# A change to a kernel

A Trainium2 kernel in raw Bass. Each change is traced through the code before it is run; then its result is given, and at the end why.

## The inputs

From the reference program:

~~~python
D_MODEL = 1024
BATCH = 1
SEQ = 512
DEPTH = 1
F32 = jnp.float32
EPS = 1e-6
MEM_LEN = 256
GRID_W = 64
CONV_W = 3
ML_HEADS = 4
ML_HEAD_DIM = 128
ML_WIDTH = ML_HEADS * ML_HEAD_DIM
ML_CHUNK = 64
NA_HEADS = 8
NA_HEAD_DIM = 64
NA_WIDTH = NA_HEADS * NA_HEAD_DIM
NA_WIN_ROWS_MAX = 8
NA_WIN_COLS = 16
XA_HEADS = 4
XA_HEAD_DIM = 128
XA_WIDTH = XA_HEADS * XA_HEAD_DIM
N_BRANCHES = 3
D_FF = 2816
IN_SPLITS = (ML_WIDTH, ML_WIDTH, ML_WIDTH, ML_WIDTH, 4 * ML_HEADS, 3 * NA_WIDTH, XA_WIDTH, N_BRANCHES * D_MODEL)
IN_WIDTH = sum(IN_SPLITS)
NEG_INIT = -1e30
DEPTH_2 = 2
N_A = DEPTH_2 // 2
N_B = DEPTH_2 - N_A
N_HEADS = 16
HEAD_DIM = D_MODEL // N_HEADS
Q_BLOCK = 128
_drawn_inputs = setup_inputs
def setup_inputs(seed=0):
    out = dict(first_inputs(seed))
    for name, value in second_inputs(seed + 1).items():
        if name != "x":
            out[name + "_2"] = value
    return out
def setup_inputs(seed=0):
    import zlib
    import numpy as np
    out = dict(_drawn_inputs(seed))
    spreads = {}
    factors = {'b_ml_igate': 8.0,
     'b_ml_conv': 7.156,
     'ml_norm_g': 2.826,
     'na_rpb': 5.397,
     'mem_norm_g': 8.0,
     'b_merge_gate': 8.0,
     'b_ffn_conv': 4.186,
     'attn_norm_2': 3.394,
     'ffn_norm_2': 5.395,
     'kv_norm_2': 28.728,
     'k_norm_2': 32.707,
     'q_norm_2': 27.253}
    for name, (base, spread) in spreads.items():
        noise = np.random.default_rng([zlib.crc32(name.encode()), seed]).standard_normal(out[name].shape)
        drawn = base * np.exp(spread * noise) if base else spread * noise
        out[name] = __import__('jax').numpy.asarray(drawn.astype(out[name].dtype))
    for name, factor in factors.items():
        out[name] = (out[name] * factor).astype(out[name].dtype)
    return out
~~~

## The kernel

This version passes the check below. Parts that the changes do not touch are left out, as marked.

~~~python
import numpy as np
import concourse.bass as bass
from concourse import mybir
F32 = mybir.dt.float32
F32R = mybir.dt.float32r
ALU = mybir.AluOpType
ACT = mybir.ActivationFunctionType
AX = mybir.AxisListType
P = 128
D = 1024
KB = D // P
S = 512
TB = S // P
M = 256
MB = M // P
# ... lines 16 to 18 left out
UW = KB * P
EPS = 1e-6
NEG = -1e30
ML_H, XA_H, FA_PAIRS, NA_PAIRS = 4, 4, 8, 4
# ... lines 23 to 31 left out
COL, NCOL = {}, 0
for _n, _w in _COLS:
    COL[_n] = NCOL
    NCOL += _w
SLOTS = []
for _n in range(4):
    SLOTS.append((("memk", _n), None))
for _n in range(4):
    SLOTS.append((("memv", _n), None))
for _n in range(4):
    SLOTS.append((("xq", _n), None))
for _j, _un in enumerate((("naq", 0), ("nak", 0), ("nav", 0), ("gate", 0), None, None, None, None)):
    SLOTS.append((_un, ("xa", _j // 4, _j % 4)))
for _p in range(3):
    for _s, _un in enumerate((("naq", _p + 1), ("nak", _p + 1), ("nav", _p + 1), None)):
# ... lines 47 to 57 stand in the diff
BIAS_AFTER = {("naq", 0): 0, ("naq", 1): 1, ("naq", 3): 2, ("mlq", 0): 3}
STEPS = [s for _, s in SLOTS if s is not None and s[0] in ("xa", "na")]
# ... lines 60 to 96 stand in the diff
    def fixed(name, shape, dt=F32):
        t = nc.alloc_sbuf_tensor_at(name, shape, dt, offset=top[0])
# ... lines 99 to 103 left out
    X = fixed("X", [P, KB, S])
    XH = fixed("XH", [P, KB, S], F32R)
    XL = fixed("XL", [P, KB, S], F32R)
    RAW = fixed("RAW", [P, NSLOT, UW])
    WH = fixed("WH", [P, NSLOT, UW], F32R)
    WL = fixed("WL", [P, NSLOT, UW], F32R)
    R = fixed("R", [P, S])
    RM = fixed("RM", [P, M])
    SS = fixed("SS", [P, S])
    SQ = fixed("SQ", [P, S])
    TA = fixed("TA", [P, S])
    TC = fixed("TC", [P, S])
    TD = fixed("TD", [P, S])
    TE = fixed("TE", [P, S])
    ONES = fixed("ONES", [P, P])
    BLK = fixed("BLK", [P, P])
    IDN = fixed("IDN", [P, P])
    LO = fixed("LO", [P, P])
    UP = fixed("UP", [P, P])
    PAR = fixed("PAR", [P, NCOL])
    HB = fixed("HB", [P, 24])
    UT = fixed("UT", [P, TB, 64])
    EPSC = fixed("EPSC", [P, 2])
    GE = fixed("GE", [P, KB])
# ... lines 128 to 133 left out
    def at(name, kib, shape, dt=F32):
        n = 4
        for d in shape[1:]:
            n *= d
        assert kib * 1024 + n <= 91 * 1024
        return nc.alloc_sbuf_tensor_at(name, shape, dt, offset=zone + int(kib * 1024))
    NM = at("NM", 90, [P, 2, P])
    Y = at("Y", 0, [P, 12, S])
    MEMT = at("MEMT", 0, [P, KB, M])
    SX = at("SX", 24, [P, 2, S])
    PT = at("PT", 28, [P, 2, S])
    PB = at("PB", 32, [P, 3, S])
    ZERO = at("ZERO", 32, [P, M])
    GU = at("GU", 34, [64, 2, S])
    Q = at("Q", 38, [P, 2, S])
    K = at("K", 42, [P, 2, S])
    V = at("V", 46, [P, 2, TB, P])
    SO = at("SO", 50, [P, 2, S])
    XQ = at("XQ", 38, [P, 4, S])
    MK = at("MK", 46, [P, 4, M])
    MV = at("MV", 50, [P, MB, 4 * P])
    GT = at("GT", 54, [64, 4, S])
    UE = at("UE", 54, [P, ML_H, 4, S])
    MH = at("MH", 62, [P, KB, M], F32R)
    ML = at("ML", 70, [P, KB, M], F32R)
    QN = at("QN", 62, [P, 2, S])
# ... lines 160 to 166 stand in the diff
    GL = at("GL", 72, [P, KB, S], F32R)
# ... lines 168 to 173 left out
    FV = at("FV", 40, [P, 2, TB, P])
    FG = at("FG", 44, [P, 2, S])
    FX = at("FX", 48, [P, 2, S])
    FP = at("FP", 52, [P, 2, S])
    CB = at("CB", 56, [P, 2, 2, S])
    FY = at("FY", 64, [P, KB, S])
# ... lines 180 to 185 stand in the diff
    TRB = bank[4:6]
    OB = bank[6:8]
    NB = bank[7]
    gates_d = nc.dram_tensor("gates_scratch", [2, 64, S], F32, kind="Internal").ap()
    fc_d = nc.dram_tensor("forget_scratch", [16, S], F32, kind="Internal").ap()
    sem = nc.alloc_semaphore
    raw_full = [sem(f"raw_full{s}") for s in range(NSLOT)]
# ... lines 193 to 199 stand in the diff
    epi_done, half_act, v_src, v_ready = sem("epi_done"), sem("half_act"), sem("v_src"), sem("v_ready")
    extra_full = sem("extra_full")
    s_full, s_read, mx_ready, p_exp, p_ready = (sem(n) for n in ("s_full", "s_read", "mx_ready", "p_exp", "p_ready"))
    t_full, t_out, pv_done, o_free = sem("t_full"), sem("t_out"), sem("pv_done"), sem("o_free")
    bias_in = [sem("bias_in0"), sem("bias_in1")]
    bias_ready = sem("bias_ready")
    gate_dve, gate_act, gates_out, ue_in = sem("gate_dve"), sem("gate_act"), sem("gates_out"), sem("ue_in")
    e_arg, e_ready, ms_full, ms_read, mp_ready, mpv_done, nd_free = (
        sem(n) for n in ("e_arg", "e_ready", "ms_full", "ms_read", "mp_ready", "mpv_done", "nd_free"))
    h_ready, h_sq, h_sum, h_rs, y_arg, y_done = (sem(n) for n in ("h_ready", "h_sq", "h_sum", "h_rs", "y_arg", "y_done"))
    yh_ready, y_ready = sem("yh_ready"), sem("y_ready")
    mg_arg, mg_act, mrg, mrg_hi, mrg_lo = (sem(n) for n in ("mg_arg", "mg_act", "mrg", "mrg_hi", "mrg_lo"))
    conv_ready, glu_ready, ff_ready, ffh_ready, ffl_ready = (
        sem(n) for n in ("conv_ready", "glu_ready", "ff_ready", "ffh_ready", "ffl_ready"))
# ... lines 214 to 219 left out
        sem(n) for n in ("fs_full", "fs_read", "fmx", "fp_exp", "fp_ready", "ft_full", "ft_out", "fpv", "fo_free",
                         "fy"))
    oh_ready, ol_ready = sem("oh_ready"), sem("ol_ready")
    out_done = sem("out_done")
    def col(name, n=0, rows=slice(0, P)):
        return PAR[rows, bass.ds(COL[name] + n, 1)]
    def blk(t, n):
        return t[:, bass.ds(n, 1), :].rearrange("p o s -> p (o s)")
# ... lines 228 to 230 left out
    def _(sp):
        def load(u0, j, i, per, src, width):
            s = (u0 + j) % NSLOT
            if u0 + j >= NSLOT:
                sp.wait_ge(lo_ready, i * per + (u0 + j - NSLOT + 1))
            sp.dma_start(RAW[:, s, 0:width], src).then_inc(raw_full[s], 16)
# ... lines 237 to 240 left out
        def stream_down(name, w):
            with sp.Fori(0, 2) as i:
                for j in range(12):
                    k0 = sum(DOWN_KC[:j % 3]) * P
# ... lines 245 to 256 stand in the diff
                    sp.wait_ge(unit_done, 8)
                if p >= 2:
                    sp.wait_ge(s_read, 2 * (SIDX[("na", p - 2, 3)] + 1))
                sp.dma_start(BN[:, p % 2, :, :, :], A["rpb"][p, :, :, :, :]).then_inc(bias_in[p % 2], 16)
            heads = {("mlq", 1): (0,), ("mlq", 2): (1, 2, 3)}.get(UNITS[u], ())
            if heads:
# ... lines 263 to 265 left out
                else:
                    sp.wait_ge(o_free, 2 + 4)
                for h in heads:
# ... lines 269 to 281 stand in the diff
        stream_down("down0", A["w_down0"])
# ... lines 283 to 287 left out
        for p in range(FA_PAIRS + 1):
# ... lines 289 to 295 stand in the diff
                    if pp >= 2:
                        sp.wait_ge(fs_read, 8 * (pp - 1))
# ... lines 298 to 308 left out
    def _(pool):
        def lo(u0, j, i, per):
            s = (u0 + j) % NSLOT
            pool.wait_ge(hi_ready, i * per + (u0 + j + 1))
            nc.gpsimd.tensor_tensor(WL[:, s, :], RAW[:, s, :], WH[:, s, :].bitcast(F32), ALU.subtract)\
                .then_inc(lo_ready, 1)
        def los(name, iters, per):
            with pool.Fori(0, iters) as i:
                for j in range(per):
                    lo(U[name], j, i, per)
# ... lines 319 to 338 left out
        for u in range(NATT):
            lo(0, u, 0, 0)
            if UNITS[u] in BIAS_AFTER:
# ... lines 342 to 349 left out
                for half in range(2):
                    r = BN[64 * half:64 * half + 64, p % 2, :, :, :].rearrange("p a m j -> p (a m) j")
                    high = r[:, :, 16:64]
                    nc.gpsimd.affine_select(out=high, in_=high, compare_op=ALU.is_ge, fill=NEG, base=7 - 16,
# ... lines 354 to 360 stand in the diff
        los("ain", 6, 4)
# ... lines 362 to 370 left out
    def _(act):
        A_ = nc.scalar.activation
        def hi(u0, j, i, per):
            if not isinstance(i, int) or u0 + j + i * per < NUNITS:
                s = (u0 + j) % NSLOT
                act.wait_ge(raw_full[s], i * (16 * per // NSLOT) + 16 * ((u0 + j) // NSLOT + 1))
                if u0 + j >= NSLOT:
# ... lines 378 to 418 stand in the diff
                for j in range(2):
# ... lines 420 to 428 left out
            if st and st[0] in ("ml", "end") and st[1] >= 1:
                h = st[1] - 1
                if st[2] == 2:
                    act.wait_ge(h_ready, h + 1)
# ... lines 433 to 455 stand in the diff
                act.dma_start(gates_d[0, :, :], GU[:, 0, :]).then_inc(gates_out, 16)
                act.dma_start(gates_d[1, :, :], GU[:, 1, :]).then_inc(gates_out, 16)
            if st and st[0] in ("xa", "na"):
                g = SIDX[st]
                nk = M if st[0] == "xa" else S
                for j in range(2):
# ... lines 462 to 464 left out
                    A_(PT[:, j, 0:nk], TRB[j][:, 0:nk], ACT.Copy).then_inc(t_out, 1)
        for n in range(12):
            act.wait_ge(y_ready, n + 1)
# ... lines 468 to 484 stand in the diff
                    if not (at_end and j + AHEAD >= per):
# ... lines 486 to 499 left out
            else:
                with act.Fori(0, iters) as i:
# ... lines 502 to 507 stand in the diff
                    act.drain()
# ... lines 509 to 546 left out
        for p in range(FA_PAIRS + 1):
            for s in range(4):
# ... lines 549 to 566 left out
                if p == 0 and s == 0:
                    act.wait_ge(fgate_dve, 1)
                    A_(FC[:, 2, :], FC[:, 2, :], ACT.Abs)
                    act.drain()
# ... lines 571 to 577 stand in the diff
                    act.wait_ge(f_g, p + 1)
                    A_(TE[:], TC[:], ACT.Exp, scale=-1.0).then_inc(f_th, 1)
# ... lines 580 to 597 left out
    @block.vector
# ... lines 599 to 606 stand in the diff
        v.memset(SS[:], 0.0)
# ... lines 608 to 613 stand in the diff
        v.tensor_tensor(GE[:], fin, fin, ALU.mult)
# ... lines 615 to 626 stand in the diff
                v.tensor_tensor(out_, b[:, 0:in1.shape[1]], in1, ALU.mult).then_inc(lin_free, 1)
# ... lines 628 to 630 left out
        def conv3(c, taps, n, bias, off):
# ... lines 632 to 638 left out
            for k in range(3):
# ... lines 640 to 646 left out
                else:
                    last = v.scalar_tensor_tensor(out=TC[:, 0:S - d], in0=c[:, d:S], scalar=w[k],
# ... lines 649 to 659 stand in the diff
                if m % 4 == 0:
# ... lines 661 to 669 stand in the diff
                nk = M if st[0] == "xa" else S
# ... lines 671 to 717 left out
            if st and st[0] in ("ml", "end") and st[1] >= 1:
# ... lines 719 to 727 stand in the diff
                    v.tensor_tensor(FI[:, 1, :], bank[7][:], FI[:, 1, :], ALU.max)
                    v.tensor_copy(TE[:], bank[4][:])
                    v.tensor_copy(SS[:], bank[6][:]).then_inc(nd_free, 1)
# ... lines 731 to 733 left out
                if s == 2:
                    v.reciprocal(FI[:, 1, :], FI[:, 1, :])
                    dve.drain()
                    v.tensor_tensor(FI[:, 0, :], FI[:, 0, :], TE[:], ALU.mult)
# ... lines 738 to 753 stand in the diff
                trs = [e[0] for e in EXTRA[t]]
                if "tr" in trs:
                    dve.wait_ge(extra_full, extras + trs.index("tr") + 1)
# ... lines 757 to 764 left out
                elif kind in ("memv", "nav", "mlv"):
# ... lines 766 to 772 stand in the diff
                    v.tensor_scalar(GT[:, 0, :], TA[0:64, :], col("gb", 0, slice(0, 64)), None, ALU.add)
                    v.tensor_scalar(TA[64:128, :], TA[64:128, :], col("gb", 0, slice(64, 128)), None, ALU.add)
# ... lines 775 to 797 stand in the diff
                    c = n if kind == "mlq" else 4 + n
                    conv3(TA, ("mlc0", "mlc1", "mlc2"), c, "mlb", -1).then_inc(half_act, 1)
                    halfs += 1
# ... lines 801 to 859 stand in the diff
                v.memset(TC[:], 0.0)
# ... lines 861 to 905 left out
                    v.tensor_tensor(dst[:], LB[(O["ain"] + j) % 2][:], SS[:], ALU.mult).then_inc(lin_free, 1)
# ... lines 907 to 944 left out
        for p in range(FA_PAIRS + 1):
            o0 = O["fa"] + FA_L * p
            for s in range(4):
# ... lines 948 to 968 left out
                if p < FA_PAIRS:
# ... lines 970 to 981 left out
                    dve.wait_ge(unit_done, U["fa"] + 4 * p + s + 1)
                    b = LB[(o0 + (0, 2, 4, 6)[s]) % 2]
# ... lines 984 to 990 stand in the diff
                            v.tensor_tensor_scan(FC[:, 1, :], TE[0:16, :], FC[:, 0, :], 0.0, ALU.mult, ALU.add)\
# ... lines 992 to 1014 left out
    def _(pe):
        mm = nc.tensor.matmul
        def unit(u0, j, i, per, kc, xh, xl, k0, dst, start=True, stop=True, width=S, ready=None, before_last=None):
            s = (u0 + j) % NSLOT
            pe.wait_ge(lo_ready, i * per + (u0 + j + 1))
            for k in range(kc):
                if before_last and k == kc - 1:
                    before_last()
                if ready:
                    pe.wait_ge(ready[0], ready[1] + k + 1)
                w = slice(k * P, (k + 1) * P)
                a, b = xh[:, k0 + k, 0:width], xl[:, k0 + k, 0:width]
                mm(dst[:, 0:width], WH[:, s, w], a, start=start and k == 0, stop=False)
                mm(dst[:, 0:width], WH[:, s, w], b, start=False, stop=False)
                last = mm(dst[:, 0:width], WL[:, s, w], a, start=False, stop=stop and k == kc - 1)
            last.then_inc(unit_done, 1)
        def norm(name, src, width, total):
            pe.wait_ge(split_ready, total)
            if NORM[name]:
                pe.wait_ge(r_ready, NORM[name])
            if name == "down0":
                mm(bank[6][:], ONES[:], TC[:], start=True, stop=True).then_inc(fin_sum, 1)
# ... lines 1037 to 1044 stand in the diff
        def products(st):
            kind, p, s = st
# ... lines 1047 to 1081 left out
        for t, (un, st) in enumerate(SLOTS):
# ... lines 1083 to 1109 left out
                    .then_inc(ms_full, 1)
            if before and before[0] in ("xa", "na"):
# ... lines 1112 to 1131 stand in the diff
                                                   IDN[0:64, 0:64])
                else:
                    pe.wait_ge(v_src, VEV[e[1:]] + 1)
# ... lines 1135 to 1138 left out
            if st and st[0] in ("xa", "na"):
                for j in range(2):
                    pe.wait_ge(p_ready, 2 * g + j + 1)
                    if g >= 1:
                        pe.wait_ge(t_out, 2 * g + j - 1)
# ... lines 1144 to 1161 stand in the diff
                    pe.wait_ge(lin_free, i * per + (O[name] + j + 1))
# ... lines 1163 to 1258 left out
def _units(w):
    k, n = w.shape
    return np.ascontiguousarray(w.reshape(k // P, P, n // P, P).transpose(2, 1, 0, 3).reshape(n // P, P, k))
def _cols(v):
    return np.asarray(v).reshape(-1, P).T
def kernel(**inp):
# ... lines 1265 to 1267 left out
    w_in = g["w_in"][0]
    c_ml, c_g, c_na, c_xa, c_mg = 0, 2048, 2064, 3600, 4112
    ml = [_units(w_in[:, c_ml + 512 * k:c_ml + 512 * (k + 1)]) for k in range(4)]
    na = [_units(w_in[:, c_na + 512 * k:c_na + 512 * (k + 1)]) for k in range(3)]
    xq = _units(w_in[:, c_xa:c_xa + 512])
# ... lines 1273 to 1276 left out
    for q, (src, b) in enumerate(((0, bi[0]), (2, bi[1]), (1, bf[0]), (3, bf[1]))):
        wg[:, 32 * q:32 * q + 4] = w_in[:, c_g + 4 * src:c_g + 4 * src + 4]
# ... lines 1279 to 1286 stand in the diff
    def pairs(w, parts):
# ... lines 1288 to 1334 left out
~~~

## The check

Each version is built for the chip and then run in the instruction-level simulator with its race detector on. The run must end, and the outputs must be finite and agree with the reference within bounds. A version can fail by a data race, a semaphore race, a deadlock, NaN or inf, wrong values, a read of memory that it has not written, or a refusal by the build. The simulator fills memory that was never written with NaN and refuses most reads of bytes that still belong to an earlier tile.

## Change 1, to the kernel above

~~~diff
--- before.py
+++ after.py
@@ -47,11 +47,11 @@
         SLOTS.append((_un, ("na", _p, _s)))
 for _s, _un in enumerate(("mlq", "mlk", "mlv", "mlo")):
     SLOTS.append(((_un, 0), ("na", 3, _s)))
-for _h in range(4):
+for _h in range(3):
     for _s, _un in enumerate(("mlq", "mlk", "mlv", "mlo")):
-        SLOTS.append(((_un, _h + 1) if _h < 3 else None, ("ml", _h, _s)))
-for _s in range(4):
-    SLOTS.append((None, ("end", 4, _s)))
+        SLOTS.append(((_un, _h + 1), ("ml", _h, _s)))
+for _q in range(8):
+    SLOTS.append((("mg", _q) if _q < 6 else None, ("ml", 3, _q) if _q < 4 else ("end", 4, _q - 4)))
 UNITS = [u for u, _ in SLOTS if u is not None]
 UIDX = {u: n for n, u in enumerate(UNITS)}
 NATT = len(UNITS)
@@ -60,37 +60,40 @@
 SIDX = {s: n for n, s in enumerate(STEPS)}
 LEV = {}
 VEV = {}
-EXTRA = []
+PRE, EXTRA = [], []
+GATE_T = SLOTS.index((("gate", 0), ("xa", 0, 3)))
 _prev = None
 for _t, (_un, _st) in enumerate(SLOTS):
-    if _un is not None:
-        LEV[_un] = len(LEV)
+    _pre = [("hn", _st[1] - 1)] if _st and _st[0] in ("ml", "end") and _st[1] >= 1 and _st[2] == 3 else []
     _ex = []
-    if _prev is not None and _prev[0] in ("memv", "nav", "mlv", "gate"):
+    if _prev is not None and _prev[0] in ("memv", "nav", "mlv"):
         _ex.append(("tr",) + _prev)
-    if _st is not None and _st[0] in ("ml", "end") and _st[1] >= 1 and _st[2] == 2:
-        _ex.append(("hn", _st[1] - 1))
-    for _e in _ex:
+    if _t == GATE_T + 4:
+        _ex.append(("tr", "gate", 0))
+    for _e in _pre + ([_un] if _un else []) + _ex:
         LEV[_e] = len(LEV)
         if _e[0] == "tr":
             VEV[_e[1:]] = len(VEV)
+    PRE.append(_pre)
     EXTRA.append(_ex)
     _prev = _un
 NL1 = len(LEV)
 U, O = {}, {}
 _u, _o = NATT, NL1
-for _n, _nu, _no in (("merge", 48, 48), ("out", 8, 8), ("up0", 44, 44), ("down0", 24, 8), ("ain", 24, 24),
+for _n, _nu, _no in (("merge", 42, 42), ("out", 8, 8), ("up0", 44, 44), ("down0", 24, 8), ("ain", 24, 24),
                      ("aout", 8, 8), ("up1", 44, 44), ("down1", 24, 8), ("f", 1, 1), ("fa", 32, 0)):
     U[_n], O[_n] = _u, _o
     _u, _o = _u + _nu, _o + _no
+UM, OM = U["merge"] - 6, O["merge"] - 6
 FA_L = 7
 _o = O["fa"] + FA_L * FA_PAIRS
 for _n, _nu, _no in (("bout", 8, 8), ("up2", 44, 44), ("down2", 24, 8)):
     U[_n], O[_n] = _u, _o
     _u, _o = _u + _nu, _o + _no
 NUNITS = _u
-SPL = {"x": 0, "mem": 8, "out": 16, "down0": 24, "aout": 32, "down1": 40, "bout": 48}
-NORM = {"x": 0, "mem": 1, "out": 2, "down0": 3, "aout": 4, "down1": 5, "bout": 6}
+HALF = ("mlq", "mlk", "mlo", "mg")
+SPL = {"mem": 0, "x": 8, "out": 16, "down0": 24, "aout": 32, "down1": 40, "bout": 48}
+NORM = {"mem": 0, "x": 1, "out": 2, "down0": 3, "aout": 4, "down1": 5, "bout": 6}
 def two_blocks(nc, A, out):
     base = (nc.sbuf_base + 63) // 64 * 64
     top = [base]
@@ -160,7 +163,8 @@
     KN = at("KN", 66, [P, 2, S])
     VN = at("VN", 70, [P, 2, TB, P])
     BN = at("BN", 74, [P, 2, 2, 14, GRID])
-    FI = at("FI", 86, [P, 2, S])
+    FI = at("FI", 54, [P, 2, S])
+    EG = at("EG", 76, [P, 6, S])
     YH = at("YH", 24, [P, 12, S], F32R)
     YL = at("YL", 48, [P, 12, S], F32R)
     GH = at("GH", 0, [P, KB, S], F32R)
@@ -180,6 +184,7 @@
     FC = at("FC", 80, [16, 3, S])
     NMR = at("NMR", 86, [P, 2, P], F32R)
     IDR = at("IDR", 87, [P, P], F32R)
+    UE_AT = (0, 3, 2, 1)
     bank = [nc.alloc_psum_tensor(f"bank{b}", [P, S], F32) for b in range(8)]
     LB = bank[0:2]
     SB = bank[2:4]
@@ -193,7 +198,7 @@
     hi_ready, lo_ready, unit_done = sem("hi_ready"), sem("lo_ready"), sem("unit_done")
     lin_free = sem("lin_free")
     par_ready = sem("par_ready")
-    x_in, par_in, mem_in, consts, masks = sem("x_in"), sem("par_in"), sem("mem_in"), sem("consts"), sem("masks")
+    x_in, par_in, mem_in, consts, masks = [sem(f"x_in{h}") for h in range(4)], sem("par_in"), sem("mem_in"), sem("consts"), sem("masks")
     sq_ready, split_ready = sem("sq_ready"), sem("split_ready")
     fin_sum = sem("fin_sum")
     norm_sum, r_ready = sem("norm_sum"), sem("r_ready")
@@ -245,12 +250,12 @@
                     kw = DOWN_KC[j % 3] * P
                     load(U[name], j, i, 12,
                          w[bass.ds(i * 4 + j // 3, 1), :, k0:k0 + kw].rearrange("o p n -> p (o n)"), kw)
-        for h in range(4):
-            sp.dma_start(X[:, 2 * h:2 * h + 2, :], A["x"][:, 2 * h:2 * h + 2, :]).then_inc(x_in, 16)
         sp.dma_start(PAR[:], A["par"]).then_inc(par_in, 16)
         sp.dma_start(MEMT[:], A["mem"]).then_inc(mem_in, 16)
         for u in range(NATT):
             load(0, u, 0, 0, A["w_att"][u, :, :], UW)
+            if u < 4:
+                sp.dma_start(X[:, 2 * u:2 * u + 2, :], A["x"][:, 2 * u:2 * u + 2, :]).then_inc(x_in[u], 16)
             if UNITS[u] in BIAS_AFTER:
                 p = BIAS_AFTER[UNITS[u]]
                 if p == 0:
@@ -269,13 +274,16 @@
                     for g in range(2):
                         for d in range(2):
                             row = gates_d[g, 32 * d + h, :]
-                            sp.dma_start(UE[:, h, 2 * g + d, :], row.partition_broadcast(P)).then_inc(ue_in, 16)
-        with sp.Fori(0, 4) as i:
+                            sp.dma_start(UE[:, UE_AT[h], 2 * g + d, :], row.partition_broadcast(P)).then_inc(ue_in, 16)
+        for j in range(6):
+            c0 = 3 * UW + j % 3 * (UW // 2)
+            load(U["merge"], j, 0, 0, A["w_mrg"][j // 3, :, c0:c0 + UW // 2], UW // 2)
+        with sp.Fori(1, 4) as i:
             for j in range(12):
                 n, r = j // 6, j % 6
                 wd = UW if r < 3 else UW // 2
                 c0 = r * UW if r < 3 else 3 * UW + (r - 3) * wd
-                load(U["merge"], j, i, 12,
+                load(UM, j, i, 12,
                      A["w_mrg"][bass.ds(i * 2 + n, 1), :, c0:c0 + wd].rearrange("o p n -> p (o n)"), wd)
         stream("out", A["w_out"], 2, 4)
         stream("up0", A["w_up0"], 11, 4)
@@ -289,7 +297,7 @@
             for j in range(4):
                 if p < FA_PAIRS:
                     load(U["fa"], 4 * p + j, 0, 0, A["w_fa"][4 * p + j, :, :], UW)
-                if p >= 1 and j == 0:
+                if p >= 1 and j == 1:
                     pp = p - 1
                     if pp == 0:
                         sp.wait_ge(fc_out, 16)
@@ -354,7 +362,11 @@
                                             pattern=[[0, 28], [-1, 48]], channel_multiplier=1)\
                         .then_inc(bias_ready, 1)
                     pool.drain()
-        los("merge", 4, 12)
+        for j in range(6):
+            lo(U["merge"], j, 0, 0)
+        with pool.Fori(1, 4) as i:
+            for j in range(12):
+                lo(UM, j, i, 12)
         los("out", 2, 4)
         los("up0", 11, 4)
         los("down0", 2, 12)
@@ -378,41 +390,49 @@
                     act.wait_ge(unit_done, i * per + (u0 + j - NSLOT + 1))
                 A_(WH[:, s, :], RAW[:, s, :], ACT.Copy).then_inc(hi_ready, 1)
         AHEAD = 3
+        LN_EXP = "natural_log_exp_and_others"
         def split(src, n, name, g, dst, width=S):
             c = SPL[name] + n
-            if not (isinstance(c, int) and c == 0):
-                act.wait_ge(split_ready, c)
-            A_(SQ[:, 0:width], src, ACT.Square)
+            if c >= 2:
+                act.wait_ge(split_ready, c - 1)
+            A_((SQ, TE)[c % 2][:, 0:width], src, ACT.Square)
             A_(dst, src, ACT.Identity, scale=g).then_inc(sq_ready, 1)
         def rstd(name, dst, width, inv):
+            if name != "down0":
+                act.preload_act_table_set(LN_EXP)
             act.wait_ge(norm_sum, NORM[name] + 1)
-            A_(SQ[:, 0:width], NB[:, 0:width], ACT.Ln, scale=inv, bias=EPSC[:, 0:1])
+            A_(TE[:, 0:width], NB[:, 0:width], ACT.Ln, scale=inv, bias=EPSC[:, 0:1])
             act.drain()
-            A_(dst, SQ[:, 0:width], ACT.Exp, scale=-0.5).then_inc(r_ready, 1)
+            A_(dst, TE[:, 0:width], ACT.Exp, scale=-0.5).then_inc(r_ready, 1)
+        act.preload_act_table_set(LN_EXP)
         act.wait_ge(par_in, 16)
-        act.wait_ge(x_in, 64)
-        for n in range(KB):
-            split(X[:, n, :], n, "x", col("mix_g", n), XH[:, n, :])
         act.wait_ge(mem_in, 16)
         for n in range(KB):
             split(MEMT[:, n, :], n, "mem", col("mem_g", n), MH[:, n, :], M)
-            if n < 3:
-                hi(0, n, 0, 0)
-        act.wait_ge(consts, 8)
+        def x_split(n):
+            if n % 2 == 0:
+                act.wait_ge(x_in[n // 2], 16)
+            split(X[:, n, :], n, "x", col("mix_g", n), XH[:, n, :])
+        for n in range(AHEAD):
+            hi(0, n, 0, 0)
         act.wait_ge(masks, 1)
-        act.wait_ge(par_ready, 1)
-        A_(GE[:], GE[:], ACT.Ln, bias=EPSC[:, 0:1])
+        rstd("mem", RM[:], M, 1.0 / D)
         act.drain()
-        A_(GE[:], GE[:], ACT.Exp, scale=0.5)
-        act.wait_ge(split_ready, 16)
-        rstd("x", R[:], S, 1.0 / D)
-        act.drain()
-        rstd("mem", RM[:], M, 1.0 / D)
-        na_y = 0
+        x_split(0)
+        x_split(1)
         for t, (un, st) in enumerate(SLOTS):
             u = UIDX[un] if un else None
             if un:
                 hi(0, u + AHEAD, 0, 0)
+            if t < 6:
+                x_split(t + 2)
+            if un == ("xq", 0):
+                act.drain()
+                rstd("x", R[:], S, 1.0 / D)
+                act.wait_ge(par_ready, 1)
+                A_(GE[:], GE[:], ACT.Ln, bias=EPSC[:, 0:1])
+                act.drain()
+                A_(GE[:], GE[:], ACT.Exp, scale=0.5)
             if st and st[0] in ("xa", "na"):
                 g = SIDX[st]
                 nk = M if st[0] == "xa" else S
@@ -433,23 +453,29 @@
                     A_(SQ[:], FI[:, 0, :], ACT.Square).then_inc(h_sq, 1)
                 if st[2] == 3:
                     act.wait_ge(h_sum, h + 1)
+                    act.preload_act_table_set(LN_EXP)
                     A_(TD[:], TD[:], ACT.Ln, scale=1.0 / P, bias=EPSC[:, 0:1])
                     act.drain()
                     A_(TD[:], TD[:], ACT.Exp, scale=-0.5).then_inc(h_rs, 1)
-            if un and un[0] in ("mlq", "mlk", "mlo"):
-                k = sum(1 for x in UNITS[:u] if x[0] in ("mlq", "mlk", "mlo"))
+            if un and un[0] in HALF:
+                k = sum(1 for x in UNITS[:u] if x[0] in HALF)
                 act.wait_ge(half_act, k + 1)
                 if un[0] == "mlo":
                     A_(SO[:, un[1] % 2, :], TA[:], ACT.Tanh, scale=0.5).then_inc(y_arg, 1)
+                elif un[0] == "mg":
+                    q = un[1]
+                    A_(EG[:, q, :], TA[:], ACT.Tanh, scale=0.5, bias=HB[:, q % 3 * 8 + q // 3:q % 3 * 8 + q // 3 + 1])\
+                        .then_inc(y_arg, 1)
                 else:
                     A_(TA[:], TC[:], ACT.Tanh, scale=0.5).then_inc(y_arg, 1)
-            if un and un[0] == "gate":
+            if t == GATE_T + 1:
                 act.wait_ge(gate_dve, 1)
                 A_(GT[:, 2, :], GT[:, 2, :], ACT.Abs)
                 act.drain()
                 A_(GT[:, 2, :], GT[:, 2, :], ACT.Exp, scale=-1.0)
                 act.drain()
                 A_(GT[:, 2, :], GT[:, 2, :], ACT.Ln, bias=ONES[0:64, 0:1]).then_inc(gate_act, 1)
+            if t == GATE_T + 4:
                 act.wait_ge(gate_dve, 2)
                 A_(GU[:, 1, :], GU[:, 1, :], ACT.Exp, scale=-1.0).then_inc(gate_act, 1)
                 act.wait_ge(gate_act, 2)
@@ -468,17 +494,23 @@
             if n == 0:
                 act.wait_ge(y_done, ML_H)
             A_(YH[:, n, :], Y[:, n, :], ACT.Copy).then_inc(yh_ready, 1)
-        with act.Fori(0, 4) as i:
+        def merged_hi(i, n):
+            act.wait_ge(mrg, i * 2 + (n + 1))
+            A_(blk(GH, i * 2 + n), TA[:], ACT.Copy).then_inc(mrg_hi, 1)
+        for n in range(2):
+            for b in range(3):
+                hi(U["merge"], 3 * n + b + AHEAD, 0, 0)
+            merged_hi(0, n)
+        with act.Fori(1, 4) as i:
             for n in range(2):
                 for b in range(3):
-                    hi(U["merge"], 6 * n + b + AHEAD, i, 12)
-                    act.wait_ge(mg_arg, i * 6 + (3 * n + b + 1))
+                    hi(UM, 6 * n + b + AHEAD, i, 12)
+                    act.wait_ge(mg_arg, i * 6 + (3 * n + b - 5))
                     A_(TC[:] if b == 0 else TD[:] if b == 1 else TE[:], TA[:], ACT.Tanh, scale=0.5,
                        bias=HB[:, bass.ds(i * 2 + (b * 8 + n), 1)]).then_inc(mg_act, 1)
                 for b in range(3):
-                    hi(U["merge"], 6 * n + 3 + b + AHEAD, i, 12)
-                act.wait_ge(mrg, i * 2 + (n + 1))
-                A_(blk(GH, i * 2 + n), TA[:], ACT.Copy).then_inc(mrg_hi, 1)
+                    hi(UM, 6 * n + 3 + b + AHEAD, i, 12)
+                merged_hi(i, n)
         def residual(name, iters, per, outs, gain, last=False, between=None):
             def body(i, at_end):
                 for j in range(per):
@@ -502,6 +534,7 @@
                     body(i, False)
                 act.wait_ge(split_ready, SPL[name] + KB)
                 if name == "down0":
+                    act.preload_act_table_set(LN_EXP)
                     act.wait_ge(fin_sum, 1)
                     A_(TD[:], bank[6][:], ACT.Ln, scale=1.0 / D, bias=EPSC[:, 1:2])
                     act.wait_ge(norm_sum, NORM[name] + 1)
@@ -571,7 +604,7 @@
                     A_(FC[:, 2, :], FC[:, 2, :], ACT.Exp, scale=-1.0)
                     act.drain()
                     A_(FC[:, 2, :], FC[:, 2, :], ACT.Ln, bias=ONES[0:16, 0:1]).then_inc(fgate_act, 1)
-                if p == 0 and s == 1:
+                if p == 0 and s == 2:
                     act.wait_ge(fgate_dve, 2)
                     act.dma_start(fc_d[:, :], FC[:, 1, :]).then_inc(fc_out, 16)
                 if p < FA_PAIRS and s == 3:
@@ -599,8 +632,9 @@
     def _(dve):
         v = nc.vector
         def split(src, n, name, g, h, l, width=S, acc=SS):
-            dve.wait_ge(sq_ready, SPL[name] + n + 1 if isinstance(n, int) else n + (SPL[name] + 1))
-            v.tensor_tensor(acc[:, 0:width], acc[:, 0:width], SQ[:, 0:width], ALU.add)
+            c = SPL[name] + n
+            dve.wait_ge(sq_ready, c + 1)
+            v.tensor_tensor(acc[:, 0:width], acc[:, 0:width], (SQ, TE)[c % 2][:, 0:width], ALU.add)
             v.scalar_tensor_tensor(out=l, in0=src, scalar=g, in1=h.bitcast(F32), op0=ALU.mult,
                                    op1=ALU.subtract).then_inc(split_ready, 1)
         dve.sem_inc(lin_free, 2)
@@ -608,6 +642,8 @@
         v.memset(TD[:, 0:M], 0.0)
         dve.wait_ge(par_in, 16)
         v.tensor_scalar(HB[:], PAR[:, COL["bmg"]:COL["bmg"] + 24], 0.5, None, ALU.mult)
+        mlg = PAR[:, COL["mlg"]:COL["mlg"] + ML_H]
+        v.tensor_scalar(mlg, mlg, 0.5, None, ALU.mult)
         ag = PAR[:, COL["ag0"]:COL["ag0"] + KB]
         fin = PAR[:, COL["fin"]:COL["fin"] + KB]
         v.tensor_tensor(ag, ag, fin, ALU.mult)
@@ -615,12 +651,11 @@
         v.tensor_scalar(PAR[:, COL["qn"]:COL["qn"] + 1], PAR[:, COL["qn"]:COL["qn"] + 1], 0.125, None, ALU.mult)
         dve.drain().then_inc(par_ready, 1)
         for n in range(KB):
+            split(MEMT[:, n, :], n, "mem", col("mem_g", n), MH[:, n, :], ML[:, n, :], M, TD)
+            dve.drain()
+        def x_split(n):
             split(X[:, n, :], n, "x", col("mix_g", n), XH[:, n, :], XL[:, n, :])
             dve.drain()
-        for n in range(KB):
-            split(MEMT[:, n, :], n, "mem", col("mem_g", n), MH[:, n, :], ML[:, n, :], M, TD)
-            dve.drain()
-        dve.wait_ge(r_ready, 2)
         def read_lin(ev, out_, in1, scalar=None):
             b = LB[LEV[ev] % 2]
             if scalar is None:
@@ -649,11 +684,11 @@
                                                   in1=TC[:, 0:S - d], op0=ALU.mult, op1=ALU.add)
             return last
         halfs = 0
-        vsrc = 0
         extras = 0
-        pairs = 0
         MC = 0.25 * 128 ** -0.5
         for t, (un, st) in enumerate(SLOTS):
+            if un in (("memk", 0), ("xq", 0)):
+                dve.wait_ge(r_ready, 1 if un[0] == "memk" else 2)
             if st and st[0] == "ml":
                 h, s = st[1], st[2]
                 m = 4 * h + s
@@ -661,9 +696,9 @@
                     dve.wait_ge(ue_in, 64 * (h + 1))
                 if m == 0:
                     dve.wait_ge(t_full, 2 * len(STEPS))
-                v.tensor_scalar(SX[:, 0, P * s:S], UE[:, h, 0, P * s:S], UT[:, s, h:h + 1], 0.0,
+                v.tensor_scalar(SX[:, 0, P * s:S], UE[:, UE_AT[h], 0, P * s:S], UT[:, s, h:h + 1], 0.0,
                                 ALU.subtract, ALU.max)
-                v.tensor_scalar(SX[:, 1, 0:P * (s + 1)], UE[:, h, 1, 0:P * (s + 1)], UT[:, s, 32 + h:33 + h], 0.0,
+                v.tensor_scalar(SX[:, 1, 0:P * (s + 1)], UE[:, UE_AT[h], 1, 0:P * (s + 1)], UT[:, s, 32 + h:33 + h], 0.0,
                                 ALU.subtract, ALU.max).then_inc(e_arg, 1)
             if st and st[0] in ("xa", "na"):
                 g = SIDX[st]
@@ -719,9 +754,9 @@
                 h, s = st[1] - 1, st[2]
                 if s == 0:
                     dve.wait_ge(mpv_done, 4 * h + 4)
-                    v.scalar_tensor_tensor(out=FI[:, 0, :], in0=bank[5][:], scalar=-1.0, in1=UE[:, h, 2, :],
+                    v.scalar_tensor_tensor(out=FI[:, 0, :], in0=bank[5][:], scalar=-1.0, in1=UE[:, UE_AT[h], 2, :],
                                            op0=ALU.mult, op1=ALU.max)
-                    v.scalar_tensor_tensor(out=FI[:, 1, :], in0=bank[7][:], scalar=-1.0, in1=UE[:, h, 3, :],
+                    v.scalar_tensor_tensor(out=FI[:, 1, :], in0=bank[7][:], scalar=-1.0, in1=UE[:, UE_AT[h], 3, :],
                                            op0=ALU.mult, op1=ALU.max)
                     dve.drain()
                     v.tensor_tensor(FI[:, 0, :], bank[5][:], FI[:, 0, :], ALU.max)
@@ -738,16 +773,14 @@
                     v.tensor_tensor(FI[:, 1, :], FI[:, 1, :], SS[:], ALU.mult)
                     dve.drain()
                     v.tensor_tensor(FI[:, 0, :], FI[:, 0, :], FI[:, 1, :], ALU.add).then_inc(h_ready, 1)
-                if s == 3:
-                    dve.wait_ge(h_rs, h + 1)
-                    v.scalar_tensor_tensor(out=FI[:, 0, :], in0=FI[:, 0, :], scalar=col("mlg", h), in1=TD[:],
-                                           op0=ALU.mult, op1=ALU.mult)
-                    dve.drain()
-                    v.scalar_tensor_tensor(out=FI[:, 0, :], in0=SO[:, h % 2, :], scalar=1.0, in1=FI[:, 0, :],
-                                           op0=ALU.add, op1=ALU.mult)
-                    dve.drain()
-                    v.tensor_scalar(Y[:, 4 + h, :], FI[:, 0, :], 0.5, None, ALU.mult).then_inc(y_done, 1)
-                    dve.drain()
+            for e in PRE[t]:
+                extras += 1
+                dve.wait_ge(extra_full, extras)
+                v.tensor_copy(TD[:], LB[LEV[e] % 2][:]).then_inc(lin_free, 1)
+                dve.drain().then_inc(h_sum, 1)
+                v.scalar_tensor_tensor(out=FI[:, 0, :], in0=SO[:, e[1] % 2, :], scalar=1.0, in1=FI[:, 0, :],
+                                       op0=ALU.add, op1=ALU.mult)
+                dve.drain()
             if un:
                 kind, n = un
                 dve.wait_ge(unit_done, UIDX[un] + 1)
@@ -766,7 +799,6 @@
                     w = M if kind == "memv" else S
                     read_lin(un, TC[:, 0:w], RM[:] if kind == "memv" else R[:])
                     dve.drain().then_inc(v_src, 1)
-                    vsrc += 1
                 elif kind == "gate":
                     read_lin(un, TA[:], R[:])
                     dve.drain()
@@ -775,23 +807,6 @@
                     dve.drain()
                     v.tensor_scalar(GT[:, 1, :], TA[64:128, :], 0.0, None, ALU.min)
                     v.tensor_copy(GT[:, 2, :], TA[64:128, :]).then_inc(gate_dve, 1)
-                    dve.wait_ge(gate_act, 1)
-                    v.tensor_tensor(GT[:, 1, :], GT[:, 1, :], GT[:, 2, :], ALU.subtract)
-                    v.memset(TE[0:64, :], 1.0)
-                    dve.drain()
-                    v.tensor_tensor_scan(GT[0:32, 2, :], TE[0:32, :], GT[0:32, 1, :], 0.0, ALU.mult, ALU.add)
-                    v.tensor_tensor_scan(GT[32:64, 2, ::-1], TE[32:64, :], GT[32:64, 1, ::-1], 0.0, ALU.mult,
-                                         ALU.add)
-                    dve.drain()
-                    v.tensor_tensor(GT[:, 3, :], GT[:, 0, :], GT[:, 2, :], ALU.subtract)
-                    dve.drain()
-                    v.tensor_tensor_scan(GU[0:32, 0, :], GT[0:32, 3, :], GT[0:32, 3, :], NEG, ALU.max, ALU.max)
-                    v.tensor_tensor_scan(GU[32:64, 0, ::-1], GT[32:64, 3, ::-1], GT[32:64, 3, ::-1], NEG, ALU.max,
-                                         ALU.max)
-                    dve.drain()
-                    v.tensor_tensor(GU[:, 1, :], GT[:, 2, :], GU[:, 0, :], ALU.add).then_inc(gate_dve, 1)
-                    vsrc += 1
-                    dve.drain().then_inc(v_src, 1)
                 elif kind in ("mlq", "mlk"):
                     read_lin(un, TA[:], R[:])
                     dve.drain()
@@ -801,59 +816,84 @@
                     dve.wait_ge(y_arg, halfs)
                     v.scalar_tensor_tensor(out=(Q if kind == "mlq" else K)[:, n % 2, :], in0=TA[:], scalar=1.0,
                                            in1=TC[:], op0=ALU.add, op1=ALU.mult)
-                elif kind == "mlo":
+                elif kind in ("mlo", "mg"):
                     read_lin(un, TA[:], R[:])
                     dve.drain().then_inc(half_act, 1)
                     halfs += 1
                     dve.wait_ge(y_arg, halfs)
                 dve.drain().then_inc(epi_done, 1)
+            if t < 6:
+                for n in ((0, 1, 2) if t == 0 else (t + 2,)):
+                    x_split(n)
+            if t == GATE_T + 2:
+                dve.wait_ge(gate_act, 1)
+                v.tensor_tensor(GT[:, 1, :], GT[:, 1, :], GT[:, 2, :], ALU.subtract)
+                v.memset(TE[0:64, :], 1.0)
+                dve.drain()
+                v.tensor_tensor_scan(GT[0:32, 2, :], TE[0:32, :], GT[0:32, 1, :], 0.0, ALU.mult, ALU.add)
+                v.tensor_tensor_scan(GT[32:64, 2, ::-1], TE[32:64, :], GT[32:64, 1, ::-1], 0.0, ALU.mult,
+                                     ALU.add)
+            if t == GATE_T + 3:
+                v.tensor_tensor(GT[:, 3, :], GT[:, 0, :], GT[:, 2, :], ALU.subtract)
+                dve.drain()
+                v.tensor_tensor_scan(GU[0:32, 0, :], GT[0:32, 3, :], GT[0:32, 3, :], NEG, ALU.max, ALU.max)
+                v.tensor_tensor_scan(GU[32:64, 0, ::-1], GT[32:64, 3, ::-1], GT[32:64, 3, ::-1], NEG, ALU.max,
+                                     ALU.max)
+                dve.drain()
+                v.tensor_tensor(GU[:, 1, :], GT[:, 2, :], GU[:, 0, :], ALU.add).then_inc(gate_dve, 1)
+                dve.drain().then_inc(v_src, 1)
             for e in EXTRA[t]:
                 extras += 1
                 dve.wait_ge(extra_full, extras)
                 b = LB[LEV[e] % 2]
-                if e[0] == "hn":
-                    v.tensor_copy(TD[:], b[:]).then_inc(lin_free, 1)
-                    dve.drain().then_inc(h_sum, 1)
+                kind, n = e[1:]
+                if kind == "memv":
+                    d, w = MV[:, :, n * P:(n + 1) * P], M
+                elif kind == "nav":
+                    d, w = VN[:, n % 2, :, :], S
+                elif kind == "mlv":
+                    d, w = V[:, n % 2, :, :], S
                 else:
-                    kind, n = e[1:]
-                    if kind == "memv":
-                        d, w = MV[:, :, n * P:(n + 1) * P], M
-                    elif kind == "nav":
-                        d, w = VN[:, n % 2, :, :], S
-                    elif kind == "mlv":
-                        d, w = V[:, n % 2, :, :], S
-                    else:
-                        d, w = UT[:], 4 * 64
-                    v.tensor_copy(d, b[:, 0:w].rearrange("p (t c) -> p t c", c=d.shape[2])).then_inc(lin_free, 1)
-                    dve.drain().then_inc(v_ready, 1)
+                    d, w = UT[:], 4 * 64
+                v.tensor_copy(d, b[:, 0:w].rearrange("p (t c) -> p t c", c=d.shape[2])).then_inc(lin_free, 1)
+                dve.drain().then_inc(v_ready, 1)
+            if PRE[t]:
+                h = PRE[t][0][1]
+                dve.wait_ge(h_rs, h + 1)
+                v.scalar_tensor_tensor(out=Y[:, 4 + h, :], in0=FI[:, 0, :], scalar=col("mlg", h), in1=TD[:],
+                                       op0=ALU.mult, op1=ALU.mult).then_inc(y_done, 1)
+                dve.drain()
         dve.sem_inc(y_ready, 12 - 2)
         for n in range(12):
             dve.wait_ge(yh_ready, n + 1)
             v.tensor_tensor(YL[:, n, :], Y[:, n, :], YH[:, n, :].bitcast(F32), ALU.subtract).then_inc(mrg_lo, 1)
-        with dve.Fori(0, 4) as i:
+        def merge_block(i, n, gates, u0, o0, j0):
+            for b in range(3):
+                g = gates[b]
+                dve.wait_ge(unit_done, i * 12 + (u0 + j0 + b + 1))
+                v.scalar_tensor_tensor(out=g, in0=g, scalar=1.0, in1=LB[(o0 + j0 + b) % 2][:],
+                                       op0=ALU.add, op1=ALU.mult).then_inc(lin_free, 1)
+                dve.drain()
+                if b == 1:
+                    v.tensor_tensor(gates[0], gates[0], gates[1], ALU.add)
+            v.tensor_tensor(gates[0], gates[0], gates[2], ALU.add)
+            dve.drain()
+            v.tensor_scalar(TA[:], gates[0], 0.5, None, ALU.mult).then_inc(mrg, 1)
+            dve.wait_ge(mrg_hi, i * 2 + (n + 1))
+            v.tensor_tensor(blk(GL, i * 2 + n), TA[:], blk(GH, i * 2 + n).bitcast(F32), ALU.subtract)\
+                .then_inc(mrg_lo, 1)
+            dve.drain()
+        for n in range(2):
+            merge_block(0, n, [EG[:, 3 * n + b, :] for b in range(3)], U["merge"], O["merge"], 3 * n)
+        with dve.Fori(1, 4) as i:
             for n in range(2):
                 for b in range(3):
                     j = 6 * n + b
-                    dve.wait_ge(unit_done, i * 12 + (U["merge"] + j + 1))
-                    v.tensor_tensor(TA[:], LB[(O["merge"] + j) % 2][:], R[:], ALU.mult).then_inc(lin_free, 1)
+                    dve.wait_ge(unit_done, i * 12 + (UM + j + 1))
+                    v.tensor_tensor(TA[:], LB[(OM + j) % 2][:], R[:], ALU.mult).then_inc(lin_free, 1)
                     dve.drain().then_inc(mg_arg, 1)
-                    dve.wait_ge(mg_act, i * 6 + (3 * n + b + 1))
-                for b in range(3):
-                    j = 6 * n + 3 + b
-                    g = (TC, TD, TE)[b]
-                    dve.wait_ge(unit_done, i * 12 + (U["merge"] + j + 1))
-                    v.scalar_tensor_tensor(out=g[:], in0=g[:], scalar=1.0, in1=LB[(O["merge"] + j) % 2][:],
-                                           op0=ALU.add, op1=ALU.mult).then_inc(lin_free, 1)
-                    dve.drain()
-                    if b == 1:
-                        v.tensor_tensor(TC[:], TC[:], TD[:], ALU.add)
-                v.tensor_tensor(TC[:], TC[:], TE[:], ALU.add)
-                dve.drain()
-                v.tensor_scalar(TA[:], TC[:], 0.5, None, ALU.mult).then_inc(mrg, 1)
-                dve.wait_ge(mrg_hi, i * 2 + (n + 1))
-                v.tensor_tensor(blk(GL, i * 2 + n), TA[:], blk(GH, i * 2 + n).bitcast(F32), ALU.subtract)\
-                    .then_inc(mrg_lo, 1)
-                dve.drain()
+                    dve.wait_ge(mg_act, i * 6 + (3 * n + b - 5))
+                merge_block(i, n, (TC[:], TD[:], TE[:]), UM, OM, 6 * n + 3)
         def residual(name, iters, per, outs, gain, last=False, between=None):
             v.memset(SS[:], 0.0)
             if name == "down0":
@@ -984,7 +1024,7 @@
                     if s < 2:
                         v.tensor_tensor(TA[:], b[:], R[:], ALU.mult).then_inc(lin_free, 1)
                         dve.drain().then_inc(q_raw, 1)
-                        if p == 0 and s == 0:
+                        if p == 0 and s == 1:
                             dve.wait_ge(fgate_act, 1)
                             v.tensor_tensor(FC[:, 0, :], FC[:, 2, :], FC[:, 0, :], ALU.subtract)
                             dve.drain()
@@ -1037,8 +1077,6 @@
             mm(NB[:, 0:width], ONES[:], src, start=True, stop=True).then_inc(norm_sum, 1)
         pe.wait_ge(consts, 8)
         pe.wait_ge(masks, 1)
-        norm("x", SS[:], S, 16)
-        norm("mem", TD[:, 0:M], M, 16)
         def need(un):
             pe.wait_ge(epi_done, UIDX[un] + 1)
         extras = 0
@@ -1112,20 +1150,27 @@
                 products(before)
             if before and before[0] == "ml":
                 ml_products(before[1], before[2])
+            for e in PRE[t]:
+                pe.wait_ge(lin_free, LEV[e] + 1)
+                pe.wait_ge(h_sq, e[1] + 1)
+                mm(LB[LEV[e] % 2][:], ONES[:], SQ[:], start=True, stop=True).then_inc(extra_full, 1)
             if un:
                 o = LEV[un]
                 pe.wait_ge(lin_free, o + 1)
                 if un[0] in ("memk", "memv"):
-                    unit(0, UIDX[un], 0, 0, KB, MH, ML, 0, LB[o % 2], width=M)
+                    unit(0, UIDX[un], 0, 0, KB, MH, ML, 0, LB[o % 2], width=M,
+                         ready=(split_ready, SPL["mem"]) if t == 0 else None)
                 else:
-                    unit(0, UIDX[un], 0, 0, KB, XH, XL, 0, LB[o % 2])
+                    unit(0, UIDX[un], 0, 0, KB, XH, XL, 0, LB[o % 2],
+                         ready=(split_ready, SPL["x"]) if un == ("xq", 0) else None)
+                if t == 0:
+                    norm("mem", TD[:, 0:M], M, SPL["mem"] + KB)
+                if un == ("xq", 0):
+                    norm("x", SS[:], S, SPL["x"] + KB)
             for e in EXTRA[t]:
                 o = LEV[e]
                 pe.wait_ge(lin_free, o + 1)
-                if e[0] == "hn":
-                    pe.wait_ge(h_sq, e[1] + 1)
-                    last = mm(LB[o % 2][:], ONES[:], SQ[:], start=True, stop=True)
-                elif e[1] == "gate":
+                if e[1] == "gate":
                     pe.wait_ge(v_src, VEV[e[1:]] + 1)
                     for k in range(TB):
                         last = nc.tensor.transpose(LB[o % 2][:, 64 * k:64 * k + 64], GT[:, 3, P * k:P * (k + 1)],
@@ -1144,18 +1189,19 @@
                     for k in range(MB if kind == "xa" else TB):
                         last = nc.tensor.transpose(TRB[j][:, P * k:P * (k + 1)], SX[:, j, P * k:P * (k + 1)], IDN[:])
                     last.then_inc(t_full, 1)
-        with pe.Fori(0, 4) as i:
+        def branch(u0, o0, j, i, b):
+            pe.wait_ge(lin_free, i * 12 + (o0 + j + 1))
+            unit(u0, j, i, 12, 4, YH, YL, (4, 0, 8)[b], LB[(o0 + j) % 2])
+        pe.wait_ge(mrg_lo, 12)
+        for j in range(6):
+            branch(U["merge"], O["merge"], j, 0, j % 3)
+        with pe.Fori(1, 4) as i:
             for j in range(12):
-                n, r = j // 6, j % 6
-                pe.wait_ge(lin_free, i * 12 + (O["merge"] + j + 1))
-                dst = LB[(O["merge"] + j) % 2]
-                if r < 3:
-                    unit(U["merge"], j, i, 12, KB, XH, XL, 0, dst)
+                if j % 6 < 3:
+                    pe.wait_ge(lin_free, i * 12 + (OM + j + 1))
+                    unit(UM, j, i, 12, KB, XH, XL, 0, LB[(OM + j) % 2])
                 else:
-                    b = (1, 0, 2)[r - 3]
-                    if j == 3:
-                        pe.wait_ge(mrg_lo, 12)
-                    unit(U["merge"], j, i, 12, 4, YH, YL, 4 * b, dst)
+                    branch(UM, OM, j, i, j % 6 - 3)
         def linear(name, iters, per, xh, xl, ready, norm_of=None, before_last=None):
             def body(i, first):
                 for j in range(per):
@@ -1279,8 +1325,9 @@
         gb[32 * q:32 * q + 4] = b
     of = {"memk": kv[0:4], "memv": kv[4:8], "xq": xq, "naq": na[0], "nak": na[1], "nav": na[2],
           "gate": _units(wg), "mlq": ml[0], "mlk": ml[1], "mlv": ml[2], "mlo": ml[3]}
+    mg = _units(w_in[:, c_mg:])
+    of["mg"] = [mg[q % 3 * 8 + q // 3] for q in range(6)]
     w_att = np.stack([of[k][n] for k, n in UNITS])
-    mg = _units(w_in[:, c_mg:])
     br = [_units(g[k][0]) for k in ("w_br_ml", "w_br_na", "w_br_xa")]
     w_mrg = np.stack([np.concatenate([mg[n], mg[8 + n], mg[16 + n], br[0][n], br[1][n], br[2][n]], axis=1)
                       for n in range(KB)])
~~~

### Trace

1. Hunks in order.
- SLOTS: six `("mg", q)` units join (ml,3,*) and (end,4,0..1).
- LEV/PRE/EXTRA: "hn" moves to PRE at s == 3, and the gate transpose moves to `GATE_T + 4`. Merge shrinks to 42 units, with `UM`/`OM`. SPL and NORM put mem before x.
- Buffers: `FI` moves 86 -> 54 KiB, `EG` is new at 76, and UE heads are permuted by `UE_AT`. `x_in` becomes four semaphores.
- SP: X loads interleave with units, merge splits into a prologue and `Fori(1, 4)`, and the fa extra load moves to j == 1.
- Pool: the same merge split.
- ACT: squares alternate SQ/TE, rstd uses TE, tables are preloaded, x splits and gate work are spread over slots, and mg tanh goes into EG.
- DVE: mirrors this. `mlg` is halved, and the SO product comes before the norm factor.
- PE: norms move to slots 0 and 8, PRE matmuls and `branch` are added.
- Host: `of["mg"]`.

2. Unit numbering. Attention had 4+4+4+12+1+16 = 45 units and now has 51; merge has 42, so `out` still starts at 93. `UM` = 45. The prologue is 51..56, i=1 j=0 is 57, and i=3 j=11 is 92. ACT hi: the last mg (unit 50) issues 53; the prologue issues `3 * n + b + AHEAD` = 54..59; the loop starts with UM+12+3 = 60. There is no gap or repeat. `load` and `lo` use the same formula, and at i=3 hi runs to 45+36+14 minus the branch offset, inside the sequence that flows into `out`.

3. Merge deadlock? NSLOT is defined in a left-out line; per = 4 and `16 * per // NSLOT` fit a ring of 4. Under that, hi 55 needs unit 51 done, which needs `mrg_lo` 12, whose YH copies ACT has already issued. `merged_hi(0, 0)` needs units 51..53, split beforehand. `merged_hi(0, 1)` needs 54..56, issued in n=0. It closes. `mg_arg` at i=1 waits 6+0-5 = 1, at i=3 last 18+5-5 = 18, and DVE increments 18 times.

4. lin_free and banks. An event o waits for o+1 with two credits at the start, so events up to o-2 are read. LEV order is pre, unit, extra; PE issues in that order and DVE reads PRE, unit, EXTRA. `OM` plus 12 equals `O["merge"]` + 6. At (ml,1,3) DVE has counted PRE in `extras` before `extras + trs.index("tr") + 1`, matching PE's order. It closes.

5. Memory of FI. UE slot 0 is 54..62 for head 0; FI is 54..58, its rows 0 and 1. Those are last read for SX at (ml,0,3). FI is first written at (ml,1,0) from rows 2 and 3 (58..62). GT (54..62) is finished before UE lands, subject to the unchanged wait in left-out lines. Clean.

6. Memory of EG, 76..88. Head 1 sits in UE slot 3 (78..86), last read at (ml,2,0). Head 2 is slot 2 (70..78); its row 3 is 76..78, read at (ml,3,0). Does ACT write `EG[:, 0, :]` under that read? DVE reads row 3, drains, and only later does `dve.drain().then_inc(half_act, 1)`; ACT waits `half_act`. Head 3 is slot 1 (62..70), untouched. GL blocks 0 and 1 are 72..76, below EG; block 2 (76) is written at i=1, after EG is used up. YL ends at 72. It closes; the top is 88 KiB, under 91.

7. SO. At (ml,h,3) ACT writes `SO[:, (h+1)%2]` while DVE needs the gate of head h-1, the same buffer. DVE reads it in PRE and drains before it signals `half_act` for mlo. Ordered. FI is rewritten by the SO product after `extra_full`, which follows `h_sq`, so ACT's Square has read it. Algebra: FI*(SO+1)*(0.5*mlg)*rstd equals the old product, and `mlg` is halved before its first use.

8. Norm start. ACT squares c waits `split_ready` c-1, so the buffer of c-2 is consumed. `rstd("mem")` writes TE only after norm_sum, which follows split_ready 8; the drain before `x_split(0)` protects TE. ACT x splits: 0, 1, then t+2. DVE: 0, 1, 2 at t=0, then t+2. At t=0 ACT split 2 waits for 9, supplied by DVE split 0 after memk 0, whose hi, lo and rstd were already issued. At t=5 c=15 waits for 14, supplied at DVE t=3. norm("x") at slot 8 waits for 16 and r_ready 1. PE `ready` starts at 0 and 8. It closes.

9. ACT drops `act.wait_ge(consts, 8)` and keeps `masks`. Who writes EPSC, and whether masks follows consts, is in left-out pool lines. Open.

10. Gate. GATE_T is 15. ACT at 16 makes gate_act 1; DVE scans at 17, GU at 18; ACT exp and DMAs at 19; PE transposes at 19 with VEV 5, v_src 6 after four memv and one nav. No cycle. At 17 the scans write GT[:, 2] with no drain, and 18 reads it after that slot's xa step, whose lines are left out. The Trainium skill's Vector page warns that a same-engine read after a write is not safe by itself; the xa work of slot 18 stands in between. It contains the softmax chain, but its drains are not printed. Open, but likely ordered.

11. `split` now has `if c >= 2` and `(SQ, TE)[c % 2]`. The old forms tested `isinstance`, and `residual` loops with `act.Fori`. If `residual` passes a register n, indexing a Python tuple by it would stop the build. The call lines are left out (486-499, 509-546). The old guards hint at such a call; the change also drops dead `vsrc`, `pairs` and `na_y`, so the guards may equally be leftovers. Open.

12. mg values. Unit q is `mg[q % 3 * 8 + q // 3]`, its bias column the same, and `EG[:, 3n+b]` matches branch order (4, 0, 8) over br ml, na, xa. Weights start at 3*UW + b*UW/2. Right.

13. fa. The FC scan at s == 1 waits fgate_act from s == 0, the DMA goes at s == 2, and SP waits for fc_out after unit loads 4 and 5, which do not depend on it. TE is rewritten by ACT at s == 3 behind `f_g`. It closes.

14. Weighing. Every printed count, bank and byte range closes. What remains rests on unseen lines: a register n in `split` (H), the undrained scan at slot 17 and the dropped consts wait (B). None is shown to fail. The riskiest new access is EG over UE head 2's row 3, closed by `dve.drain().then_inc(half_act, 1)`. The forecast is a pass, with the build as the main doubt.

Verdict before the run: it passes the check (chance of passing: 66 in 100).

### Result

The version passed the check.

## Why change 1 passed

A near version failed with a data race:

~~~text
RaceCondition: Single-core race (core 0)
READ(FI_100) without proper synchronization with prior op WRITE(FI_100) which is DVE instruction #543, but this READ is only synchronized with DVE instructions through #542.
Prior Instruction I-5392 : DVE TensorScalarPtr out=[dt.float32@FI_100_set:[[1024, 128], [1, 512]]] in=[dt.float32@SO_88_set+512:[[1024, 128], [1, 512]], 1, dt.float32@FI_100_set:[[1024, 128], [1, 512]]] op0=AluOpType.add reverse0=False op1=AluOpType.mult reverse1=False apply_transpose=False is_tensor_scalar_addr=False is_scalar_tensor_tensor=True is_tensor_tensor_scan=False negate_second_output=False 
[cut]
~~~

From that version to this one (the hunks that bear on the fault; 7 others are left out):

~~~diff
--- before.py
+++ after.py
@@ -784,4 +781,5 @@
                 v.scalar_tensor_tensor(out=FI[:, 0, :], in0=SO[:, e[1] % 2, :], scalar=1.0, in1=FI[:, 0, :],
                                        op0=ALU.add, op1=ALU.mult)
+                dve.drain()
             if un:
                 kind, n = un
~~~

The weakest place is the `PRE` block. Its `scalar_tensor_tensor` writes `(SO + 1) * FI` into `FI[:, 0, :]`, and the last product of the slot reads that into `Y[:, 4 + h, :]`. For heads 0 to 2 the slot has a unit, whose epilogue drains DVE in between. For head 3, slot `("end", 4, 3)` has `un` None (`_q` = 7) and an empty `EXTRA`. Only `dve.wait_ge(h_rs, h + 1)` would then stand between writer and reader. That wait follows `h_sum`, whose drain precedes the product, so it orders nothing after it.

The near version lacks exactly the `dve.drain()` after that product. Its message names the write `out=FI_100_set` from `SO_88_set+512`, which is `SO[:, 1, :]` (head 1 or 3), and a READ synchronized only "through #542" while the write is "#543". The reader is not named; the head 3 product into `Y` is likely, as head 1's slot drains anyway. The rule comes from the message, and the Trainium skill's VectorE page agrees: a same-engine read after write is not safe by queue order alone. The kernel before the change had a drain after each of these products. The other seven differing hunks are not printed, so whether they touch `FI` cannot be read here.

On a chip. No chip run of this version is shown, and a pass in the simulator leaves that open.

The trace in hindsight. The forecast was right. Steps 2 to 8 carried it, but the deciding drain was never named: step 7 tested only earlier readers of `SO` and `FI`, not the new product's own reader.

Step 2 is false: "4+4+4+12+1+16 = 45" adds to 41, so attention now has 47 units. "`out` still starts at 93" is 89, "`UM` = 45" is 41, the prologue is 47..52 and the last merge unit 88. The last hi is 41+36+14 = 91, with nothing to subtract. Step 3 inherits it: "hi 55 needs unit 51" is hi 51 and unit 47. The relations survive.

Steps 9, 10 and 11 rested on left-out lines. The pass shows no build stop from `split` and no reported race from the consts wait or the slot 17 scan in the simulator.

To carry over. When a change moves a vector product ahead of a signal and its reader behind a wait, check in the slot with no unit that a drain follows the product itself; a semaphore fed by an earlier drain does not cover it.
